# A change to a kernel

A Trainium2 kernel in Tile. Each change is traced through the code before it is run; then its result is given, and at the end why.

## The inputs

From the reference program:

~~~python
D_MODEL = 1024
BATCH = 1
SEQ = 1024
DEPTH = 1
CHUNK = 64
D_MIX = D_MODEL
N_GROUPS = 4
GW = D_MIX // N_GROUPS
HEAD_DIM = 64
N_HEADS_GROUP = GW // HEAD_DIM
ATTN_LEFT_CHUNKS = 8
N_BAND = ATTN_LEFT_CHUNKS + 1
REL_CLIP = 256
ATTN_SCALE = HEAD_DIM ** -0.5
NEG_INF = -1e30
RWKV_W_RANK = 32
RWKV_A_RANK = 32
RWKV_G_RANK = 64
RWKV_GN_EPS = HEAD_DIM * 1e-5
LRU_CONV = 4
LRU_C = 8.0
LRU_BLOCKS = N_HEADS_GROUP
LRU_BLOCK_DIM = GW // LRU_BLOCKS
ATTN_COLS = 3 * GW
HGRN_COLS = 4 * GW
RWKV_COLS = 3 * GW + RWKV_W_RANK + RWKV_A_RANK + RWKV_G_RANK
LRU_COLS = 2 * GW
D_IN = ATTN_COLS + HGRN_COLS + RWKV_COLS + LRU_COLS
MLP_HIDDEN = 4 * D_MODEL
RMS_EPS = 1e-6
kernel_name = 'hybrid_chunk_causal_block'
~~~

The reference program's inputs, by name, type and shape:

~~~text
x: float32 [1, 1024, 1024]
norm_mix_pre: float32 [1, 1024]
norm_mix_post: float32 [1, 1024]
norm_mlp_pre: float32 [1, 1024]
norm_mlp_post: float32 [1, 1024]
w_in: float32 [1, 1024, 3200]
w_out: float32 [1, 1024, 1024]
attn_rel_bias: float32 [1, 4, 513]
hgrn_lb_logits: float32 [1, 256]
hgrn_norm: float32 [1, 256]
rwkv_mu: float32 [1, 896]
rwkv_w0: float32 [1, 256]
rwkv_w2: float32 [1, 32, 256]
rwkv_a0: float32 [1, 256]
rwkv_a2: float32 [1, 32, 256]
rwkv_g2: float32 [1, 64, 256]
rwkv_k_k: float32 [1, 256]
rwkv_k_a: float32 [1, 256]
rwkv_r_k: float32 [1, 4, 64]
rwkv_ln_w: float32 [1, 256]
rwkv_ln_b: float32 [1, 256]
lru_conv_w: float32 [1, 4, 256]
lru_conv_b: float32 [1, 256]
lru_wa: float32 [1, 4, 64, 64]
lru_ba: float32 [1, 256]
lru_wx: float32 [1, 4, 64, 64]
lru_bx: float32 [1, 256]
lru_lambda: float32 [1, 256]
mlp_w1: float32 [1, 1024, 4096]
mlp_w2: float32 [1, 4096, 1024]
~~~

## The kernel

This version passes the check below. Parts that the changes do not touch are left out, as marked.

~~~python
import math
from contextlib import ExitStack
import concourse.bass as bass
import concourse.tile as tile
from concourse import mybir
from concourse._compat import with_exitstack
F32 = mybir.dt.float32
F32R = mybir.dt.float32r
BF16 = mybir.dt.bfloat16
I32 = mybir.dt.int32
AF = mybir.ActivationFunctionType
ALU = mybir.AluOpType
AX = mybir.AxisListType
MULT, ADD, SUB, MAX, MIN = ALU.mult, ALU.add, ALU.subtract, ALU.max, ALU.min
PSUM = bass.MemoryType.PSUM
DRAM = bass.MemoryType.DRAM
P = 128
D = 1024
SEQ = 1024
TH = 512
NK = 8
NHID = 32
NA, NB, NC, ND = 18, 11, 5, 5
PB = {"fm": 2, "pa": 2, "py": 1, "pb": 2, "ph": 1}
CH = 64
RMS_EPS = 1e-6
GN_EPS = 64 * 1e-5
GELU_C = math.sqrt(2.0 / math.pi)
DECAY_C = math.exp(-0.5)
PRIO_UP = 400
NFILL = 3
NWR, NHL, NHO, NS1, NHL2, NY = 4, 6, 4, 4, 3, 4
GROUPS = (1, 3, 4, 4, 4)
ORDER = ("RALH", "RHAL")
PRIO = {"p1": 700, "R0": 0, "A0": 0, "L0": 0, "H0": 0, "R1": 200, "A1": 0, "L1": 200, "H1": 0}
LEVELS = (32, 16, 8, 4, 2, 1)
VEC = {}
_n = 0
for _name, _w in (("g_pre", 8), ("g_mlp", 8), ("mu", 7), ("w0", 2), ("a0", 2), ("k_k", 2), ("k_a", 2),
                  ("cw", 8), ("cb", 2), ("ba", 2), ("bx", 2), ("lam", 2)):
    VEC[_name] = _n
    _n += _w
NVEC = _n
W_LO, W_K, W_R, W_V = 2560, 2048, 1792, 2304
H_Q, H_F, H_I, H_G = 768, 1024, 1280, 1536
A_Q, A_K, A_V = 0, 256, 512
L_X, L_G = 2688, 2944
def win_groups():
    fm = [W_LO, W_K, W_K + P, W_R, W_R + P, W_V, W_V + P, H_F, H_F + P, H_Q, H_Q + P]
    out = [(c, P) for c in fm]
    out += [(H_I, 256), (H_G, 256)]
    out += [(c, P) for c in (A_K, A_K + P, A_Q, A_Q + P)]
    out += [(A_V, 256)]
    out += [(c, P) for c in (L_X, L_X + P, L_G, L_G + P)]
    return out
@with_exitstack
def body(ctx: ExitStack, tc: tile.TileContext, A: dict, out: bass.AP, dbg=None, stop_after=None):
    nc = tc.nc
    V, S, G, T = nc.vector, nc.scalar, nc.gpsimd, nc.tensor
    const = ctx.enter_context(tc.tile_pool(name="const", bufs=1))
    dram = ctx.enter_context(tc.tile_pool(name="dram", bufs=1, space=DRAM))
    small = ctx.enter_context(tc.tile_pool(name="small", bufs=2))
    uid = [0]
    def nm(base):
        uid[0] += 1
        return f"{base}_{uid[0]}"
    def bank(name, tag="pa"):
        return psp.tile([P, 512], F32, tag=tag, name=nm(name), bufs=PB[tag])
    def load(name, shape, pool=const):
        t = pool.tile(shape, F32, tag=name, name=name)
        nc.sync.dma_start(t[:], A[name])
        return t
    vecs = const.tile([P, NVEC], F32, tag="vecs", name="vecs")
    ident = const.tile([P, P], F32, tag="ident", name="ident")
    ones = const.tile([P, P], F32, tag="ones", name="ones")
    G.memset(ones[:], 1.0)
    bcol = const.tile([P, 4], F32, tag="bcol", name="bcol")
# ... lines 78 to 81 left out
    warm = const.tile([P, 1], F32, tag="warm", name="warm")
    S.activation(warm[:], bcol[:, 0:1], AF.Sqrt)
    B_EPS, B_LN, B_4EPS, B_GN = (bcol[:, i:i + 1] for i in range(4))
    def vec(name, i=0):
        c = VEC[name] + i
        return vecs[:, c:c + 1]
    consts = {}
    def load_consts():
# ... lines 90 to 95 left out
        lm8 = keep.tile([P, 6 * CH], mybir.dt.uint8, tag="lm8", name="lm8")
        V.tensor_copy(lm8[:], lm)
        consts["lmask"] = lm8
        om = keep.tile([P, 25], F32, tag="om", name="om")
        V.tensor_scalar(om[:, 0:7], vecs[:, VEC["mu"]:VEC["mu"] + 7], -1.0, 1.0, MULT, ADD)
        V.tensor_scalar(om[:, 9:11], vecs[:, VEC["k_k"]:VEC["k_k"] + 2], -1.0, None, MULT)
        for i, name in ((13, "bx"), (15, "k_k"), (17, "k_a"), (21, "w0"), (23, "a0")):
            V.tensor_scalar(om[:, i:i + 2], vecs[:, VEC[name]:VEC[name] + 2], 0.5, None, MULT)
        V.tensor_scalar(om[:, 19:21], om[:, 17:19], -1.0, 1.0, MULT, ADD)
        consts["om"] = om
    def wload(src, eng=None):
        wp = wpool[0]
        raw = wp.tile([P, 1024], F32, tag="wr", name=nm("wr"), bufs=2)
        nc.sync.dma_start(raw[:], src)
        hi = wp.tile([P, 1024], F32R, tag="wh", name=nm("wh"))
        S.copy(hi[:], raw[:])
        lo = wp.tile([P, 1024], F32R, tag="wl", name=nm("wl"))
        (eng or G).tensor_tensor(lo[:], raw[:], hi[:].bitcast(F32), SUB)
        return hi, lo
    def split(eng_lo, hi, lo, src, scale=None):
        S.copy(hi, src)
        eng_lo.tensor_tensor(lo, src, hi.bitcast(F32), SUB)
    part1 = ctx.enter_context(ExitStack())
    wpool = [part1.enter_context(tc.tile_pool(name="wp", bufs=2))]
    psp_ = ctx.enter_context(ExitStack())
    psp = psp_.enter_context(tc.tile_pool(name="psp", bufs=1, space=PSUM))
    hp = part1.enter_context(tc.tile_pool(name="hp", bufs=8))
    ma = part1.enter_context(tc.tile_pool(name="ma", bufs=2))
    right = ctx.enter_context(ExitStack())
    keep = right.enter_context(tc.tile_pool(name="keep", bufs=1, side="right"))
    mx = right.enter_context(tc.tile_pool(name="mx", bufs=2, side="right"))
    def u(name, dt=F32):
        return ma.tile([P, 512], dt, tag="ua", name=nm(name), bufs=NA)
    def u3(name, w, dt=F32):
        return ma.tile([P, 512 // w, w], dt, tag="ua", name=nm(name), bufs=NA)
    def ub(name, dt=F32):
        return mx.tile([P, 512], dt, tag="ub", name=nm(name), bufs=NB)
    def uc(name, dt=F32):
        return mx.tile([P, 512], dt, tag="uc", name=nm(name), bufs=NC)
    def ud(name, dt=F32):
        return mx.tile([P, 512], dt, tag="ud", name=nm(name), bufs=ND)
    def ud3(name, w, dt=F32):
        return mx.tile([P, 512 // w, w], dt, tag="ud", name=nm(name), bufs=ND)
    def ub3(name, w, dt=F32):
        return mx.tile([P, 512 // w, w], dt, tag="ub", name=nm(name), bufs=NB)
    def w4(name, shape):
        return mx.tile(shape, F32, tag="w4", name=nm(name), bufs=2)
    early = {}
    lastc = keep.tile([P, 7], F32, name="lastc")
    cum_dummy = None
    x3c = [keep.tile([P, 3], F32, name=f"x3c{j}") for j in range(2)]
    hlast = [keep.tile([P, 1], F32, name=f"hlast{j}") for j in range(2)]
    kk = [keep.tile([P, SEQ], F32, name=f"kk{j}") for j in range(2)]
    vv = keep.tile([P, NK, 256], F32, name="vv")
    sp8 = keep.tile([P, 4], F32, name="sp8")
    zqs = [keep.tile([P, 4, 2, CH], F32, name=f"zq{i}") for i in range(2)]
    rs1 = keep.tile([P, 4], F32, name="rs1")
    hS = [keep.tile([P, CH], F32, name=f"hS{j}") for j in range(2)]
# ... lines 154 to 158 left out
    x1d = dram.tile([SEQ, D], F32, name="x1d")
    mixd = [dram.tile([NK, P, TH], F32, name=f"mixd{i}") for i in range(2)]
    def norm_split(hf, xs, rb):
        hs = []
        for k in range(NK):
            h = xs(k)
            V.scalar_tensor_tensor(h[:], h[:], vec("g_pre", k), rb[:], MULT, MULT)
            hi = hp.tile([P, TH], F32R, tag="hh", name=nm("hh"))
            lo = hp.tile([P, TH], F32R, tag="hl", name=nm("hl"), bufs=10)
            split(V, hi[:], lo[:], h[:])
            hs.append((hi, lo))
        return hs
    def xload(hf, k):
        h = hp.tile([P, TH], F32, tag="hl", name=nm("xT"), bufs=10)
        nc.sync.dma_start(h[:], A["xT"][:, k, hf * TH:(hf + 1) * TH])
        return h
    def inv_rms(pss, rs):
        S.activation(rs[:], pss, AF.Sqrt, bias=B_EPS, scale=1.0 / D)
        V.reciprocal(rs[:], rs[:])
    def spread(rs):
        rb = bank("rb", "fm")
        for t in range(4):
            dg = small.tile([P, P], F32, tag="pdg", name=nm("pdg"))
            V.tensor_scalar(dg[:], ident[:], rs[:, t:t + 1], None, MULT)
            T.matmul(rb[:, t * P:(t + 1) * P], ones[:], dg[:], start=True, stop=True)
        return rb
    def prep0():
        xs, sqs = [], []
# ... lines 187 to 200 left out
        rs = small.tile([P, 4], F32, tag="prs", name=nm("prs"))
# ... lines 202 to 205 left out
    def stats1():
        ss = small.tile([P, 4], F32, tag="prs", name=nm("prs"))
        for t in range(4):
            xt = wpool[0].tile([P, 1024], F32, tag="wr", name=nm("xsq"), bufs=2)
            nc.sync.dma_start(xt[:], A["x"][TH + t * P:TH + (t + 1) * P, :])
            S.activation(xt[:], xt[:], AF.Square, accum_out=ss[:, t:t + 1])
        inv_rms(ss[:], rs1)
    def prep1():
        xs = {k: xload(1, k) for k in range(2)}
        def get(k):
            h = xs[k]
            if k > 0 and k + 1 < NK:
                xs[k + 1] = xload(1, k + 1)
            return h
        return norm_split(1, get, spread(rs1))
    def proj_fm(hs, col):
        wh, wl = early.pop(col) if col in early else wload(wsrc[col][0])
        ps = bank("fm", "fm")
        for k in range(NK):
            hi, lo = hs[k]
            ks = slice(k * P, (k + 1) * P)
            T.matmul(ps[:], wh[:, ks], hi[:], start=(k == 0), stop=False)
            T.matmul(ps[:], wh[:, ks], lo[:], start=False, stop=False)
            T.matmul(ps[:], wl[:, ks], hi[:], start=False, stop=(k == NK - 1))
        return ps
# ... lines 231 to 246 left out
    def mask(i):
        return consts["masks"][:, i * P:(i + 1) * P]
    def c3(ap, t=CH):
        return ap.rearrange("p (c t) -> p c t", t=t)
    rw_state = {}
    def rwkv_shift(hf, ps, j, name):
        om = consts["om"]
        tmp = u("shtmp")
        S.activation(tmp[:], ps[:], AF.Identity, scale=om[:, j:j + 1])
        xs = u(name)
        V.scalar_tensor_tensor(xs[:, 1:TH], ps[:, 0:TH - 1], vec("mu", j), tmp[:, 1:TH], MULT, ADD)
        if hf == 0:
            V.tensor_copy(xs[:, 0:1], tmp[:, 0:1])
            V.tensor_copy(lastc[:, j:j + 1], ps[:, TH - 1:TH])
        else:
            V.scalar_tensor_tensor(xs[:, 0:1], lastc[:, j:j + 1], vec("mu", j), tmp[:, 0:1], MULT, ADD)
        return xs
    def rwkv(hf, hs):
# ... lines 265 to 272 left out
        al, be, kt, rt, vt = [], [], [], [], []
        pbon = bank("pbon")
        lam = small.tile([P, 2, 8], F32, tag="lam", name=nm("lam"))
        for j in range(2):
# ... lines 277 to 287 left out
            E = u("E")
# ... lines 289 to 307 left out
            n2 = small.tile([P, 8], F32, tag="n2", name=nm("n2"))
# ... lines 309 to 341 left out
        bon = small.tile([P, 16], F32, tag="bon", name=nm("bon"))
        S.copy(bon[:], pbon[:, 0:16])
        def prod(lh, rh, uu, p, name):
            ps = bank(name)
            for i in range(2):
                for j in range(2):
                    q = i * 2 + j
                    tsl = slice((2 * uu + i) * P, (2 * uu + i + 1) * P)
                    T.matmul(ps[:, q * P:(q + 1) * P], lh[j][64 * p:64 * p + 64, tsl],
                             rh[j][64 * p:64 * p + 64, tsl], start=True, stop=True)
            return ps[:].rearrange("p (n t) -> p n t", t=P)
# ... lines 353 to 363 left out
        d1 = dram.tile([64, 32, 32], F32, tag="d1", name=nm("d1"), bufs=2)
        d2 = dram.tile([2, 64, 32, 32], F32, tag="d2", name=nm("d2"), bufs=2)
# ... lines 366 to 371 left out
        X = u3("X", 16)
# ... lines 373 to 389 left out
        XT = w4("XT", [P, 16, CH])
# ... lines 391 to 410 left out
        p2 = bank("p2")
# ... lines 412 to 420 left out
        st = small.tile([P, 16, 6], F32, tag="st", name=nm("st"), bufs=1)
        mv = small.tile([P, 16, 2], F32, tag="mv", name=nm("mv"), bufs=1)
        for uu in range(2):
            for i in range(2):
# ... lines 425 to 445 left out
                Rs = mx.tile([P, 256], F32, tag="Rs", name=nm("Rs"), bufs=2)
                Us = mx.tile([P, 256], F32, tag="Us", name=nm("Us"), bufs=2)
# ... lines 448 to 451 left out
                for cc in range(2):
# ... lines 453 to 462 left out
                    if Sbd is not None:
# ... lines 464 to 468 left out
                        SL = mx.tile([P, 2, P], F32, tag="SL", name=nm("SL"), bufs=1)
# ... lines 470 to 486 left out
                    Sn = mx.tile([P, 2, P], F32, tag="Sbd", name=nm("Sbd"), bufs=2)
# ... lines 488 to 506 left out
        rstd = small.tile([P, 16], F32, tag="grs", name=nm("grs"), bufs=1)
# ... lines 508 to 533 left out
    def to_mix(y, hf, f0, tile2k, ptag):
        for j in range(2):
            pm = bank("pm", ptag)
            for t in range(4):
                T.transpose(pm[:, t * P:(t + 1) * P], y[t // 2][:, t % 2, j * P:(j + 1) * P], ident[:])
            m = tile2k("mx")
            S.copy(m[:], pm[:])
            nc.sync.dma_start(mixd[hf][f0 + j], m[:])
    def hgrn(hf, hs):
        lmask = consts["lmask"][:]
        fq, pfs = [], []
        kp = mx.tile([P, 2, 512], F32, tag="kp", name=nm("kp"), bufs=1)
# ... lines 546 to 579 left out
        for j in range(2):
# ... lines 581 to 619 left out
            dots = small.tile([P, 4, 2], F32, tag="dots", name=nm("dots"))
# ... lines 621 to 623 left out
            lamz = small.tile([P, 8], F32, tag="lamz", name=nm("lamz"))
# ... lines 625 to 668 left out
            ms = small.tile([P, 8], F32, tag="hms", name=nm("hms"))
# ... lines 670 to 683 left out
    def attention(hf, hs):
# ... lines 685 to 697 left out
        for h in range(4):
# ... lines 699 to 701 left out
            bias = mx.tile([P, 640], F32, tag="bias", name=nm("bias"), bufs=1)
            nc.sync.dma_start(bias[:], A["abias"][h])
            for t in range(4):
# ... lines 705 to 709 left out
                sc = mx.tile([P, 640], F32, tag="sc", name=nm("sc"), bufs=2)
                stat = small.tile([P, 4], F32, tag="stat", name=nm("stat"), bufs=4)
# ... lines 712 to 724 left out
                pt = mx.tile([P, 5, P], F32, tag="pt", name=nm("pt"), bufs=2)
# ... lines 726 to 743 left out
    def lru_setup():
        lam = vecs[:, VEC["lam"]:VEC["lam"] + 2]
        w = [keep.tile([P, 2], F32, name=f"lw{i}") for i in range(4)]
# ... lines 747 to 761 left out
    def lru(hf, hs):
        om = consts["om"]
        st = []
        cvp = mx.tile([P, 2, TH], F32, tag="cvp", name=nm("cvp"), bufs=1)
        for j in range(2):
# ... lines 767 to 777 left out
            for i in range(2):
# ... lines 779 to 781 left out
                if i == 0:
                    e = uc("le")
                    V.tensor_scalar(e[:], pg[:], vec("ba", j), 0.0, ADD, MIN)
                    S.activation(e[:], e[:], AF.Exp)
                    S.activation(g[:], pg[:], AF.Abs, bias=vec("ba", j))
                    S.activation(g[:], g[:], AF.Tanh, scale=0.5)
                    V.scalar_tensor_tensor(g[:], g[:], 1.0, e[:], ADD, MULT)
                else:
                    S.activation(g[:], pg[:], AF.Tanh, scale=0.5, bias=om[:, 13 + j:14 + j])
                pgs.append(g)
            gr, gi = pgs
            V.scalar_tensor_tensor(gi[:], gi[:], 1.0, cv, ADD, MULT)
            th = uc("lth")
            S.activation(th[:], gr[:], AF.Tanh, scale=sp8[:, j:j + 1])
            a = gr
            S.activation(a[:], gr[:], AF.Exp, scale=sp8[:, 2 + j:3 + j])
            S.activation(cv, a[:], AF.Square)
            V.scalar_tensor_tensor(cv, cv, 1.0, th[:], ADD, MULT)
            st.append((a, gi, cv))
        S.activation(cvp[:], cvp[:], AF.Sqrt, scale=0.25)
        for j in range(2):
            a, gi, sq = st[j]
            V.tensor_tensor(gi[:], gi[:], sq, MULT)
            V.tensor_tensor_scan(sq, a[:], gi[:], 0.0 if hf == 0 else hlast[j][:], MULT, ADD)
            if hf == 0:
                G.tensor_copy(hlast[j][:], sq[:, TH - 1:TH])
        for j in range(2):
            pg = proj_fm(hs, L_G + j * P)
            a, w, hh = st[j]
            S.activation(w[:], pg[:], AF.Square)
            V.tensor_scalar(w[:], w[:], GELU_C * 0.044715, GELU_C, MULT, ADD)
            V.tensor_tensor(w[:], w[:], pg[:], MULT)
# ... lines 814 to 818 left out
            nc.sync.dma_start(mixd[hf][6 + j], hh)
    gm = []
    def out_load(hf):
        mhl = []
        for k in range(NK):
            m = hp.tile([P, TH], F32, tag="hl", name=nm("mraw"), bufs=10)
            nc.sync.dma_start(m[:], mixd[hf][k])
            hi = hp.tile([P, TH], F32R, tag="hh", name=nm("mh"))
            lo = hp.tile([P, TH], F32R, tag="hl", name=nm("ml"), bufs=10)
            split(V, hi[:], lo[:], m[:])
            mhl.append((hi, lo))
        return mhl
    def out_mm(hf, mhl):
        if hf == 0:
            for n in range(2):
                gm.append(u("gpost"))
                nc.sync.dma_start(gm[n][:], A["gpost"][:, n * 512:(n + 1) * 512])
        ss = small.tile([P, 4, 2], F32, tag="oss", name=nm("oss"))
        ys = {}
        for n in range(2):
            pss = [bank("po", "fm" if t < 2 else "pa") for t in range(4)]
            for k2 in range(4):
                wh, wl = wload(A["wout"][n, k2], V if hf else G)
                for t in range(4):
                    for c in range(2):
                        k = 2 * k2 + c
                        hi, lo = mhl[k]
                        tsl = slice(t * P, (t + 1) * P)
                        cs = slice(c * 512, (c + 1) * 512)
                        T.matmul(pss[t][:], hi[:, tsl], wh[:, cs], start=(k == 0), stop=False)
                        T.matmul(pss[t][:], hi[:, tsl], wl[:, cs], start=False, stop=False)
                        T.matmul(pss[t][:], lo[:, tsl], wh[:, cs], start=False, stop=(k == NK - 1))
            for t in range(4):
                y = u("yo")
                S.activation(y[:], pss[t][:], AF.Square, accum_out=ss[:, t, n:n + 1])
                if n == 0:
                    V.tensor_copy(y[:], pss[t][:])
                ys[t, n] = (y, y if n == 0 else pss[t])
        return ys, ss
    def residual(hf, ys, ss):
        rs = small.tile([P, 4], F32, tag="ors", name=nm("ors"))
        V.tensor_tensor(rs[:], ss[:, :, 0], ss[:, :, 1], ADD)
        inv_rms(rs[:], rs)
        s2 = small.tile([P, 4, 2], F32, tag="oss", name=nm("oss"))
        for t in range(4):
            r = slice(hf * TH + t * P, hf * TH + (t + 1) * P)
            for n in (1, 0):
                ns = slice(n * 512, (n + 1) * 512)
                y, src = ys[t, n]
                xt = u("xres")
                nc.sync.dma_start(xt[:], A["x"][r, ns])
                V.scalar_tensor_tensor(y[:], src[:], rs[:, t:t + 1], gm[n][:], MULT, MULT)
                (V if n else G).tensor_tensor(y[:], y[:], xt[:], ADD)
                nc.sync.dma_start(x1d[r, ns], y[:])
                S.activation(xt[:], y[:], AF.Square, accum_out=s2[:, t, n:n + 1])
        r2 = small.tile([P, 4], F32, tag="mrs", name=nm("mrs"))
        V.tensor_tensor(r2[:], s2[:, :, 0], s2[:, :, 1], ADD)
        inv_rms(r2[:], r2)
        for t in range(4):
            for n in range(2):
                y = ys[t, n][0]
                if n:
                    V.tensor_scalar(y[:], y[:], r2[:, t:t + 1], None, MULT)
                else:
                    S.mul(y[:], y[:], r2[:, t:t + 1])
    def part2():
        right.close()
        pw1 = ctx.enter_context(tc.tile_pool(name="pw1", bufs=1, side="right", reuse_waits="tile"))
        ctx2 = ctx.enter_context(ExitStack())
        pb0 = ctx2.enter_context(tc.tile_pool(name="pb0", bufs=1, side="right", reuse_waits="tile"))
        raw0_ = ctx2.enter_context(ExitStack())
        praw0 = raw0_.enter_context(tc.tile_pool(name="praw0", bufs=1, side="right", reuse_waits="tile"))
        raw0 = [praw0.tile([P, TH], F32, name=f"raw0{k}") for k in range(NK)]
        B1 = [(pb0.tile([P, TH], F32R, name=f"b1h{k}"), pb0.tile([P, TH], F32R, name=f"b1l{k}")) for k in range(NK)]
        def raw(name):
            return pw1.tile([P, 1024], F32, tag="wr", name=nm(name), bufs=NWR)
        nhl = [0]
        hl2 = []
        def hl(name):
            nhl[0] += 1
            if hl2 and nhl[0] % (NHL + NHL2) >= NHL:
                t = hl2[0].tile([P, 2, 512], F32R, tag="hl2", name=nm(name), bufs=NHL2)
            else:
                t = pw1.tile([P, 2, 512], F32R, tag="hl", name=nm(name), bufs=NHL)
            return t
        def parts(src, name, eng):
            t = hl(name)
            S.copy(t[:, 0, :], src)
            eng.tensor_tensor(t[:, 1, :], src, t[:, 0, :].bitcast(F32), SUB)
            return t[:, 0, :], t[:, 1, :]
        hd = [dram.tile([2, P, SEQ], F32, name=f"hd{p}") for p in range(NHID // 2)]
        def mm1(ps, w, b, start, stop):
            wh, wl = w
            for k in range(4):
                ks = slice(k * P, (k + 1) * P)
                bh, bl = b[k]
                T.matmul(ps[:], wh[:, ks], bh[:], start=(start and k == 0), stop=False, skip_group_check=True)
                T.matmul(ps[:], wh[:, ks], bl[:], start=False, stop=False, skip_group_check=True)
                T.matmul(ps[:], wl[:, ks], bh[:], start=False, stop=(stop and k == 3), skip_group_check=True)
        def relu2(dst, src):
            S.activation(dst, src, AF.Relu)
            S.activation(dst, dst, AF.Square)
        def ho(name):
            return pw1.tile([P, 512], F32, tag="ho", name=nm(name), bufs=NHO)
        def put(p, i, j, h):
            nc.sync.dma_start(hd[p][i, :, j * 512:(j + 1) * 512], h[:])
        def up_first(p):
            r0 = raw("w1")
            nc.sync.dma_start(r0[:], A["w1"][2 * p])
            w = [parts(r0[:, i * 512:(i + 1) * 512], "w11", G) for i in range(2)]
            a = bankm("pa_")
            mm1(a, w[0], B1[0:4], True, True)
            s1 = pw1.tile([P, 512], F32, tag="s1", name=nm("s1"), bufs=NS1)
            S.copy(s1[:], a[:])
            return r0, a, s1, w[1]
        def up_c11(p, a, w):
            mm1(a, w, B1[4:8], False, True)
            h = ho("ho")
            S.activation(h[:], a[:], AF.Relu)
            V.scalar_tensor_tensor(h[:], a[:], 0.0, h[:], MAX, MULT)
            put(p, 0, 0, h)
        def up_rest(p, r0, a, s1, w12, Bt):
            B22, T1, T2, T3, T4 = Bt
            r1 = raw("w1")
            nc.sync.dma_start(r1[:], A["w1"][2 * p + 1])
            A11, A12, A21, A22 = r0[:, 0:512], r0[:, 512:], r1[:, 0:512], r1[:, 512:]
            sa = psc.tile([P, 512], F32, tag="sa", name=nm("sa"), bufs=2)
            G.tensor_tensor(sa[:], A21, A22, ADD)
            c = bankm("pc_")
            mm1(c, parts(sa[:], "s1", G), T1, True, True)
            s5 = psc.tile([P, 512], F32, tag="s5", name=nm("s5"), bufs=2)
            S.copy(s5[:], c[:])
            V.tensor_tensor(sa[:], sa[:], A11, SUB)
            b = bankm("pb_")
            mm1(b, parts(sa[:], "s2", G), T2, True, True)
            s6 = psc.tile([P, 512], F32, tag="s6", name=nm("s6"), bufs=2)
            V.tensor_tensor(s6[:], s1[:], b[:], ADD)
            V.tensor_tensor(A21, A11, A21, SUB)
            d = bankm("pd_")
            mm1(d, parts(A21, "s3", G), T3, True, True)
            V.tensor_tensor(s5[:], s5[:], d[:], ADD)
            if p >= NFILL:
                up_c11(p, a, w12)
            V.tensor_tensor(A12, A12, sa[:], SUB)
            mm1(c, parts(A12, "s4", V), B22, False, True)
            h = ho("ho")
            V.tensor_tensor(h[:], s6[:], c[:], ADD)
            relu2(h[:], h[:])
            put(p, 0, 1, h)
            mm1(d, parts(A22, "w22", V), T4, False, True)
            for j, z in enumerate((d, s5)):
                h = ho("ho")
                V.tensor_tensor(h[:], s6[:], z[:], ADD)
                relu2(h[:], h[:])
                put(p, 1, j, h)
# ... lines 974 to 976 left out
        def h2t(ys, k, newbank):
            ps = newbank("h2")
            for t in range(4):
                T.transpose(ps[:, t * P:(t + 1) * P], ys[t, k // 4][0][:, (k % 4) * P:(k % 4 + 1) * P], ident[:])
            return ps
        for k in range(NK):
            ps = h2t(y0, k, lambda n: bank(n, "pb"))
            S.mul(raw0[k][:], ps[:], vec("g_mlp", k))
            S.copy(B1[k][0][:], raw0[k][:])
            V.scalar_tensor_tensor(B1[k][1][:], ps[:], vec("g_mlp", k), B1[k][0][:].bitcast(F32), MULT, SUB)
        y1, ss1 = out_mm(1, m1)
        residual(1, y1, ss1)
        psp_.close()
        ps2 = ctx.enter_context(tc.tile_pool(name="ps2", bufs=1, space=PSUM, reuse_waits="tile"))
        def bankm(name):
            return ps2.tile([P, 512], F32, tag="m", name=nm(name), bufs=8)
        fst = []
        def fill(p):
            fst.append(up_first(p))
            up_c11(p, fst[p][1], fst[p][3])
        with tc.high_priority(offset=PRIO_UP):
            for p in range(NFILL):
                fill(p)
        part1.close()
        pb1_ = ctx2.enter_context(ExitStack())
        pb1 = pb1_.enter_context(tc.tile_pool(name="pb1", bufs=1, reuse_waits="tile"))
        raw1_ = pb1_.enter_context(ExitStack())
        praw1 = raw1_.enter_context(tc.tile_pool(name="praw1", bufs=1, reuse_waits="tile"))
        raw1 = [praw1.tile([P, TH], F32, name=f"raw1{k}") for k in range(NK)]
        Bt = [[(pb1.tile([P, TH], F32R, name=f"bt{i}h{k}"), pb1.tile([P, TH], F32R, name=f"bt{i}l{k}"))
               for k in range(4)] for i in range(5)]
        def bsplit(i, k, src, eng):
            split(eng, Bt[i][k][0][:], Bt[i][k][1][:], src)
        for k in range(4):
            g0, g1 = vec("g_mlp", k), vec("g_mlp", k + 4)
            b12, b22 = raw1[k][:], raw1[k + 4][:]
            b11, b21 = raw0[k][:], raw0[k + 4][:]
            pt = h2t(y1, k, bankm)
            S.mul(b12, pt[:], g0)
            V.scalar_tensor_tensor(b11, pt[:], g0, b11, MULT, SUB)
            bsplit(1, k, b11, V)
            pt = h2t(y1, k + 4, bankm)
            S.mul(b22, pt[:], g1)
            V.scalar_tensor_tensor(b11, pt[:], g1, b11, MULT, SUB)
            bsplit(2, k, b11, G)
        for k in range(4):
            b12, b22 = raw1[k][:], raw1[k + 4][:]
            b11, b21 = raw0[k][:], raw0[k + 4][:]
            G.tensor_tensor(b12, b22, b12, SUB)
            bsplit(3, k, b12, V)
            bsplit(0, k, b22, G)
            V.tensor_tensor(b11, b21, b11, SUB)
            bsplit(4, k, b11, V)
        raw1_.close()
        raw0_.close()
        psc = pb1_.enter_context(tc.tile_pool(name="psc", bufs=1, reuse_waits="tile"))
        for p in range(NHID // 2):
            if p < NFILL:
                up_rest(p, *fst[p], Bt)
            else:
                up_rest(p, *up_first(p), Bt)
        ctx2.close()
        p2 = ctx.enter_context(tc.tile_pool(name="p2", bufs=1, reuse_waits="tile"))
        hl2.append(p2)
        acc = [[p2.tile([P, 512], F32, name=f"acc{i}{t}") for t in range(4)] for i in range(7)]
        nraw = [0]
        def raw2(name):
            i = nraw[0] // 4 % (NY + 1)
            nraw[0] += 1
            if i == 0:
                return raw(name)
            return p2.tile([P, 1024], F32, tag="wr2", name=nm(name), bufs=4 * NY)
        def tsum(name):
            return p2.tile([P, 512], F32, tag="ts", name=nm(name), bufs=8)
        def group(g, ps_, last):
            ab = []
            for p in ps_:
                a0, a1, b0, b1 = (raw2(n) for n in ("ha", "ha", "wb", "wb"))
                nc.sync.dma_start(a0[:], hd[p][0])
                nc.sync.dma_start(a1[:], hd[p][1])
                nc.sync.dma_start(b0[:], A["w2"][2 * p])
                nc.sync.dma_start(b1[:], A["w2"][2 * p + 1])
                lo, hi = slice(0, 512), slice(512, 1024)
                ab.append(dict(A11=a0[:, lo], A21=a0[:, hi], A12=a1[:, lo], A22=a1[:, hi],
                               B11=b0[:, lo], B12=b0[:, hi], B21=b1[:, lo], B22=b1[:, hi]))
            def tt(eng, q, o, x, y, op):
                if o not in q:
                    q[o] = tsum(o)[:]
                eng.tensor_tensor(q[o], q[x], q[y], op)
            order = (0, 1, 4, 5, 2, 6, 3) if last else (0, 4, 5, 6, 1, 2, 3)
            for i in order:
                banks = [bankm("q") for _ in range(4)]
                for n, (p, q) in enumerate(zip(ps_, ab)):
                    if i == 4:
                        tt(V, q, "S", "A21", "A22", ADD)
                        tt(V, q, "T", "B12", "B11", SUB)
                    elif i == 5:
                        tt(V, q, "S", "S", "A11", SUB)
                        tt(V, q, "T", "B22", "T", SUB)
                    elif i == 6:
                        tt(V, q, "A21", "A11", "A21", SUB)
                        tt(V, q, "B12", "B22", "B12", SUB)
                    elif i == 2:
                        tt(V, q, "S", "A12", "S", SUB)
                    elif i == 3:
                        tt(V, q, "T", "B21", "T", SUB)
                    x, y = (("A11", "B11"), ("A12", "B21"), ("S", "B22"), ("A22", "T"), ("S", "T"), ("S", "T"),
                            ("A21", "B12"))[i]
                    ah, al = parts(q[x], "a2", G)
                    bh, bl = parts(q[y], "b2", ENGB[i])
                    for t in range(4):
                        tsl = slice(t * P, (t + 1) * P)
                        o = banks[t][:]
                        T.matmul(o, ah[:, tsl], bh, start=(n == 0), stop=False, skip_group_check=True)
                        T.matmul(o, ah[:, tsl], bl, start=False, stop=False, skip_group_check=True)
                        T.matmul(o, al[:, tsl], bh, start=False, stop=(n == len(ps_) - 1), skip_group_check=True)
                for t in range(4):
                    if g == 0:
                        S.copy(acc[i][t][:], banks[t][:])
                    else:
                        V.tensor_tensor(acc[i][t][:], acc[i][t][:], banks[t][:], ADD)
                if last:
                    finish(i)
        def add(t, o, x, y):
            V.tensor_tensor(acc[o][t][:], acc[x][t][:], acc[y][t][:], ADD)
        gmt = []
        def finish(i):
            if i == 0:
                m = raw("gmlp")
                nc.sync.dma_start(m[:], A["gmlp"])
                gmt.append(m)
            for t in range(4):
                if i == 1:
                    add(t, 1, 0, 1)
                elif i == 4:
                    pass
                elif i == 5:
                    add(t, 5, 5, 0)
                    add(t, 0, 5, 4)
                elif i == 2:
                    add(t, 2, 0, 2)
                    rows_out(t, acc[1][t], acc[2][t])
                elif i == 6:
                    add(t, 4, 6, 0)
                    add(t, 5, 5, 6)
                elif i == 3:
                    add(t, 3, 3, 5)
                    rows_out(4 + t, acc[3][t], acc[4][t])
        def rows_out(t, c0, c1):
            r = slice(t * P, (t + 1) * P)
            gm = gmt[0]
            ss = small.tile([P, 4], F32, tag="fss", name=nm("fss"), bufs=4)
            xt = raw("x1r")
            nc.sync.dma_start(xt[:], x1d[r, :])
            for n, c in ((1, c1), (0, c0)):
                ns = slice(n * 512, (n + 1) * 512)
                junk = tsum("junk")
                S.activation(junk[:], c[:], AF.Square, accum_out=ss[:, n:n + 1])
                V.tensor_tensor(c[:], c[:], gm[:, ns], MULT)
            V.tensor_tensor(ss[:, 2:3], ss[:, 0:1], ss[:, 1:2], ADD)
            S.activation(ss[:, 3:4], ss[:, 2:3], AF.Sqrt, bias=B_EPS, scale=1.0 / D)
            V.reciprocal(ss[:, 3:4], ss[:, 3:4])
            for n, c in ((1, c1), (0, c0)):
                ns = slice(n * 512, (n + 1) * 512)
                V.scalar_tensor_tensor(c[:], c[:], ss[:, 3:4], xt[:, ns], MULT, ADD)
                nc.sync.dma_start(out[r, ns], c[:])
        ENGB = (G, G, V, V, V, G, V)
        p = 0
        for g, n in enumerate(GROUPS):
            group(g, range(p, p + n), g == len(GROUPS) - 1)
            p += n
    def early_by(n):
        return tc.high_priority(offset=n) if n else ExitStack()
    for hf in range(2):
        if hf == 0:
# ... lines 1152 to 1154 left out
            for zq in zqs:
                G.memset(zq[:], 0.0)
        else:
            with early_by(PRIO["p1"]):
                hs = prep1()
# ... lines 1160 to 1167 left out
def pack(inputs):
# ... lines 1169 to 1175 left out
    tiles = []
    for c, w in win_groups():
        per = 1024 // w
        blk = w_in[:, c:c + w].reshape(NK // per, per, P, w).transpose(0, 2, 1, 3).reshape(NK // per, P, 1024)
        tiles.append(blk)
    a["win"] = np.concatenate(tiles, 0)
    fm = lambda v: v.reshape(-1, P).T
# ... lines 1183 to 1189 left out
    a["ident"] = np.eye(P, dtype=np.float32)
    t = np.arange(TH)
    a["cmask"] = np.broadcast_to((t % CH != 0).astype(np.float32), (P, TH))
    s_, t_ = np.meshgrid(np.arange(P), np.arange(P), indexing="ij")
    same = s_ // CH == t_ // CH
# ... lines 1195 to 1197 left out
    for h in LEVELS:
        m = (s_ // (2 * h) == t_ // (2 * h)) & (s_ % (2 * h) < h)
        lm.append(m.reshape(P, P // (2 * h), 2, h)[:, :, 1, :].reshape(P, CH))
    a["lmask"] = np.concatenate(lm, 1).astype(np.float32)
    half = np.zeros((P, 2), np.float32)
# ... lines 1203 to 1214 left out
    g = np.zeros((P, 4, P), np.float32)
    for i, nme in enumerate(("lru_wa", "lru_wx")):
        w = f[nme][0]
        for j in range(2):
# ... lines 1219 to 1221 left out
    rel = np.clip(np.arange(640)[None, :] - 512 - np.arange(P)[:, None], -256, 256) + 256
    ab = f["attn_rel_bias"][0][:, rel]
    ab[:, :CH, 576:] = -1e30
    ab[:, CH:, :CH] = -1e30
    a["abias"] = ab
    a["wout"] = f["w_out"][0].reshape(4, 2, P, 2, 512).transpose(3, 0, 2, 1, 4).reshape(2, 4, P, 1024)
    a["w1"] = f["mlp_w1"][0].reshape(NK, P, NHID, P).transpose(2, 1, 0, 3).reshape(NHID, P, 1024)
# ... lines 1229 to 1231 left out
def kernel(**inputs):
    import concourse.bacc as bacc
    from concourse.bass_utils import run_bass_kernel_spmd
    a = pack(inputs)
    nc = bacc.Bacc("TRN2", target_bir_lowering=False, num_devices=1)
    aps = {k: nc.dram_tensor(f"in_{k}_dram", v.shape, mybir.dt.from_np(v.dtype), kind="ExternalInput").ap()
           for k, v in a.items()}
    o = nc.dram_tensor("out_0_dram", (SEQ, D), F32, kind="ExternalOutput").ap()
    with tile.TileContext(nc) as tc:
        body(tc, aps, o)
    r = run_bass_kernel_spmd(nc, [{f"in_{k}_dram": v for k, v in a.items()}], core_ids=[0])
    return r.results[0]["out_0_dram"].reshape(1, SEQ, D)
~~~

## The check

Each version is built for the chip and then run in the instruction-level simulator with its race detector on. The run must end, and the outputs must be finite and agree with the reference within bounds. A version can fail by a data race, a semaphore race, a deadlock, NaN or inf, wrong values, a read of memory that it has not written, or a refusal by the build. The simulator fills memory that was never written with NaN and refuses most reads of bytes that still belong to an earlier tile. Tile gives a tile its slot at its first write; tiles of one tag take their slots in the order in which the code first writes them, while other ready work may be reordered; a deadlock over slots is found when the kernel is built. The race detector takes semaphore waits and drains, with what follows from them, as order. Queue order serves between TensorE's matmuls and transposes, except in the row-tile case below; on another engine it does not order a compute instruction's write after an earlier compute instruction's read, whatever the distance. It also counts as data races, when nothing orders them, two engines on one PSUM bank and 32-partition quadrant, reads included; two matmuls from different row tiles of one tiling mode into one bank and quadrant; and two Pool instructions in which different Q7 cores both read or both write the same 16 partitions, the cores being counted from each operand's start partition. A wait on an engine's compute instruction covers its earlier compute instructions. Most reads of SBUF or PSUM bytes last written under another tensor's name are refused, padding included.

## Change 1, to the kernel above

~~~diff
--- before.py
+++ after.py
@@ -29,8 +29,8 @@
 DECAY_C = math.exp(-0.5)
 PRIO_UP = 400
 NFILL = 3
-NWR, NHL, NHO, NS1, NHL2, NY = 4, 6, 4, 4, 3, 4
-GROUPS = (1, 3, 4, 4, 4)
+NWR, NHL, NHO, NS1, NHL2, NY = 5, 6, 2, 4, 3, 4
+GROUPS = (1, 3, 4, 4, 3)
 ORDER = ("RALH", "RHAL")
 PRIO = {"p1": 700, "R0": 0, "A0": 0, "L0": 0, "H0": 0, "R1": 200, "A1": 0, "L1": 200, "H1": 0}
 LEVELS = (32, 16, 8, 4, 2, 1)
@@ -860,13 +860,18 @@
         V.tensor_tensor(rs[:], ss[:, :, 0], ss[:, :, 1], ADD)
         inv_rms(rs[:], rs)
         s2 = small.tile([P, 4, 2], F32, tag="oss", name=nm("oss"))
+        xs = {}
+        for t in range(4):
+            for n in (1, 0):
+                xt = u("xres")
+                nc.sync.dma_start(xt[:], A["x"][hf * TH + t * P:hf * TH + (t + 1) * P, n * 512:(n + 1) * 512])
+                xs[t, n] = xt
         for t in range(4):
             r = slice(hf * TH + t * P, hf * TH + (t + 1) * P)
             for n in (1, 0):
                 ns = slice(n * 512, (n + 1) * 512)
                 y, src = ys[t, n]
-                xt = u("xres")
-                nc.sync.dma_start(xt[:], A["x"][r, ns])
+                xt = xs[t, n]
                 V.scalar_tensor_tensor(y[:], src[:], rs[:, t:t + 1], gm[n][:], MULT, MULT)
                 (V if n else G).tensor_tensor(y[:], y[:], xt[:], ADD)
                 nc.sync.dma_start(x1d[r, ns], y[:])
@@ -948,15 +953,18 @@
             mm1(c, parts(sa[:], "s1", G), T1, True, True)
             s5 = psc.tile([P, 512], F32, tag="s5", name=nm("s5"), bufs=2)
             S.copy(s5[:], c[:])
+            yield
             V.tensor_tensor(sa[:], sa[:], A11, SUB)
             b = bankm("pb_")
             mm1(b, parts(sa[:], "s2", G), T2, True, True)
             s6 = psc.tile([P, 512], F32, tag="s6", name=nm("s6"), bufs=2)
             V.tensor_tensor(s6[:], s1[:], b[:], ADD)
+            yield
             V.tensor_tensor(A21, A11, A21, SUB)
             d = bankm("pd_")
             mm1(d, parts(A21, "s3", G), T3, True, True)
             V.tensor_tensor(s5[:], s5[:], d[:], ADD)
+            yield
             if p >= NFILL:
                 up_c11(p, a, w12)
             V.tensor_tensor(A12, A12, sa[:], SUB)
@@ -965,6 +973,7 @@
             V.tensor_tensor(h[:], s6[:], c[:], ADD)
             relu2(h[:], h[:])
             put(p, 0, 1, h)
+            yield
             mm1(d, parts(A22, "w22", V), T4, False, True)
             for j, z in enumerate((d, s5)):
                 h = ho("ho")
@@ -1004,69 +1013,80 @@
         praw1 = raw1_.enter_context(tc.tile_pool(name="praw1", bufs=1, reuse_waits="tile"))
         raw1 = [praw1.tile([P, TH], F32, name=f"raw1{k}") for k in range(NK)]
         Bt = [[(pb1.tile([P, TH], F32R, name=f"bt{i}h{k}"), pb1.tile([P, TH], F32R, name=f"bt{i}l{k}"))
-               for k in range(4)] for i in range(5)]
+               for k in range(4)] for i in (1, 2, 3, 0, 4)]
+        Bt.insert(0, Bt.pop(3))
         def bsplit(i, k, src, eng):
             split(eng, Bt[i][k][0][:], Bt[i][k][1][:], src)
-        for k in range(4):
-            g0, g1 = vec("g_mlp", k), vec("g_mlp", k + 4)
-            b12, b22 = raw1[k][:], raw1[k + 4][:]
-            b11, b21 = raw0[k][:], raw0[k + 4][:]
+        kh = range(4)
+        b12, b22 = [z[:] for z in raw1[0:4]], [z[:] for z in raw1[4:8]]
+        b11, b21 = [z[:] for z in raw0[0:4]], [z[:] for z in raw0[4:8]]
+        for k in kh:
             pt = h2t(y1, k, bankm)
-            S.mul(b12, pt[:], g0)
-            V.scalar_tensor_tensor(b11, pt[:], g0, b11, MULT, SUB)
-            bsplit(1, k, b11, V)
+            V.scalar_tensor_tensor(b11[k], pt[:], vec("g_mlp", k), b11[k], MULT, SUB)
+            bsplit(1, k, b11[k], V if k % 2 else G)
+            S.mul(b12[k], pt[:], vec("g_mlp", k))
+        for k in kh:
             pt = h2t(y1, k + 4, bankm)
-            S.mul(b22, pt[:], g1)
-            V.scalar_tensor_tensor(b11, pt[:], g1, b11, MULT, SUB)
-            bsplit(2, k, b11, G)
-        for k in range(4):
-            b12, b22 = raw1[k][:], raw1[k + 4][:]
-            b11, b21 = raw0[k][:], raw0[k + 4][:]
-            G.tensor_tensor(b12, b22, b12, SUB)
-            bsplit(3, k, b12, V)
-            bsplit(0, k, b22, G)
-            V.tensor_tensor(b11, b21, b11, SUB)
-            bsplit(4, k, b11, V)
+            V.scalar_tensor_tensor(b11[k], pt[:], vec("g_mlp", k + 4), b11[k], MULT, SUB)
+            bsplit(2, k, b11[k], V if k % 2 else G)
+            S.mul(b22[k], pt[:], vec("g_mlp", k + 4))
+        for k in kh:
+            V.tensor_tensor(b12[k], b22[k], b12[k], SUB)
+            bsplit(3, k, b12[k], V if k % 2 else G)
+        for k in kh:
+            bsplit(0, k, b22[k], V if k % 2 else G)
+        for k in kh:
+            V.tensor_tensor(b11[k], b21[k], b11[k], SUB)
+            bsplit(4, k, b11[k], V if k % 2 else G)
         raw1_.close()
         raw0_.close()
         psc = pb1_.enter_context(tc.tile_pool(name="psc", bufs=1, reuse_waits="tile"))
-        for p in range(NHID // 2):
-            if p < NFILL:
-                up_rest(p, *fst[p], Bt)
-            else:
-                up_rest(p, *up_first(p), Bt)
+        gens = [up_rest(p, *fst[p], Bt) for p in range(2)]
+        while gens:
+            for x in list(gens):
+                if next(x, 1):
+                    gens.remove(x)
+        for p in range(2, NHID // 2):
+            for _ in up_rest(p, *(fst[p] if p < NFILL else up_first(p)), Bt):
+                pass
         ctx2.close()
-        p2 = ctx.enter_context(tc.tile_pool(name="p2", bufs=1, reuse_waits="tile"))
-        hl2.append(p2)
-        acc = [[p2.tile([P, 512], F32, name=f"acc{i}{t}") for t in range(4)] for i in range(7)]
+        p2s, p2h, p2r, p2a = (ctx.enter_context(tc.tile_pool(name=f"p2{x}", bufs=1, reuse_waits="tile"))
+                              for x in "shra")
+        hl2.append(p2h)
+        acc = [[p2a.tile([P, 512], F32, name=f"acc{i}{t}") for t in range(4)] for i in range(7)]
         nraw = [0]
         def raw2(name):
             i = nraw[0] // 4 % (NY + 1)
             nraw[0] += 1
             if i == 0:
                 return raw(name)
-            return p2.tile([P, 1024], F32, tag="wr2", name=nm(name), bufs=4 * NY)
+            return p2r.tile([P, 1024], F32, tag="wr2", name=nm(name), bufs=4 * NY)
         def tsum(name):
-            return p2.tile([P, 512], F32, tag="ts", name=nm(name), bufs=8)
+            return p2s.tile([P, 512], F32, tag="ts", name=nm(name), bufs=8)
+        def load4(p):
+            a0, a1, b0, b1 = (raw2(n) for n in ("ha", "ha", "wb", "wb"))
+            nc.sync.dma_start(a0[:], hd[p][0])
+            nc.sync.dma_start(a1[:], hd[p][1])
+            nc.sync.dma_start(b0[:], A["w2"][2 * p])
+            nc.sync.dma_start(b1[:], A["w2"][2 * p + 1])
+            lo, hi = slice(0, 512), slice(512, 1024)
+            return dict(A11=a0[:, lo], A21=a0[:, hi], A12=a1[:, lo], A22=a1[:, hi],
+                        B11=b0[:, lo], B12=b0[:, hi], B21=b1[:, lo], B22=b1[:, hi])
+        def mm2(o, x, y, t, start, stop):
+            (ah, al), (bh, bl) = x, y
+            tsl = slice(t * P, (t + 1) * P)
+            T.matmul(o[:], ah[:, tsl], bh, start=start, stop=False, skip_group_check=True)
+            T.matmul(o[:], ah[:, tsl], bl, start=False, stop=False, skip_group_check=True)
+            T.matmul(o[:], al[:, tsl], bh, start=False, stop=stop, skip_group_check=True)
+        def tt(eng, q, o, x, y, op):
+            if o not in q:
+                q[o] = tsum(o)[:]
+            eng.tensor_tensor(q[o], q[x], q[y], op)
         def group(g, ps_, last):
-            ab = []
-            for p in ps_:
-                a0, a1, b0, b1 = (raw2(n) for n in ("ha", "ha", "wb", "wb"))
-                nc.sync.dma_start(a0[:], hd[p][0])
-                nc.sync.dma_start(a1[:], hd[p][1])
-                nc.sync.dma_start(b0[:], A["w2"][2 * p])
-                nc.sync.dma_start(b1[:], A["w2"][2 * p + 1])
-                lo, hi = slice(0, 512), slice(512, 1024)
-                ab.append(dict(A11=a0[:, lo], A21=a0[:, hi], A12=a1[:, lo], A22=a1[:, hi],
-                               B11=b0[:, lo], B12=b0[:, hi], B21=b1[:, lo], B22=b1[:, hi]))
-            def tt(eng, q, o, x, y, op):
-                if o not in q:
-                    q[o] = tsum(o)[:]
-                eng.tensor_tensor(q[o], q[x], q[y], op)
-            order = (0, 1, 4, 5, 2, 6, 3) if last else (0, 4, 5, 6, 1, 2, 3)
-            for i in order:
+            ab = [load4(p) for p in ps_]
+            for i in (0, 1, 4, 5, 2, 6, 3) if last else (0, 4, 5, 6, 1, 2, 3):
                 banks = [bankm("q") for _ in range(4)]
-                for n, (p, q) in enumerate(zip(ps_, ab)):
+                for n, q in enumerate(ab):
                     if i == 4:
                         tt(V, q, "S", "A21", "A22", ADD)
                         tt(V, q, "T", "B12", "B11", SUB)
@@ -1082,69 +1102,56 @@
                         tt(V, q, "T", "B21", "T", SUB)
                     x, y = (("A11", "B11"), ("A12", "B21"), ("S", "B22"), ("A22", "T"), ("S", "T"), ("S", "T"),
                             ("A21", "B12"))[i]
-                    ah, al = parts(q[x], "a2", G)
-                    bh, bl = parts(q[y], "b2", ENGB[i])
+                    x, y = parts(q[x], "a2", G), parts(q[y], "b2", ENGB[i])
                     for t in range(4):
-                        tsl = slice(t * P, (t + 1) * P)
-                        o = banks[t][:]
-                        T.matmul(o, ah[:, tsl], bh, start=(n == 0), stop=False, skip_group_check=True)
-                        T.matmul(o, ah[:, tsl], bl, start=False, stop=False, skip_group_check=True)
-                        T.matmul(o, al[:, tsl], bh, start=False, stop=(n == len(ps_) - 1), skip_group_check=True)
+                        mm2(banks[t], x, y, t, n == 0, n == len(ab) - 1)
                 for t in range(4):
                     if g == 0:
                         S.copy(acc[i][t][:], banks[t][:])
                     else:
                         V.tensor_tensor(acc[i][t][:], acc[i][t][:], banks[t][:], ADD)
                 if last:
-                    finish(i)
-        def add(t, o, x, y):
-            V.tensor_tensor(acc[o][t][:], acc[x][t][:], acc[y][t][:], ADD)
-        gmt = []
-        def finish(i):
-            if i == 0:
-                m = raw("gmlp")
-                nc.sync.dma_start(m[:], A["gmlp"])
-                gmt.append(m)
-            for t in range(4):
-                if i == 1:
-                    add(t, 1, 0, 1)
-                elif i == 4:
-                    pass
-                elif i == 5:
-                    add(t, 5, 5, 0)
-                    add(t, 0, 5, 4)
-                elif i == 2:
-                    add(t, 2, 0, 2)
-                    rows_out(t, acc[1][t], acc[2][t])
-                elif i == 6:
-                    add(t, 4, 6, 0)
-                    add(t, 5, 5, 6)
-                elif i == 3:
-                    add(t, 3, 3, 5)
-                    rows_out(4 + t, acc[3][t], acc[4][t])
-        def rows_out(t, c0, c1):
-            r = slice(t * P, (t + 1) * P)
-            gm = gmt[0]
-            ss = small.tile([P, 4], F32, tag="fss", name=nm("fss"), bufs=4)
-            xt = raw("x1r")
-            nc.sync.dma_start(xt[:], x1d[r, :])
-            for n, c in ((1, c1), (0, c0)):
-                ns = slice(n * 512, (n + 1) * 512)
-                junk = tsum("junk")
-                S.activation(junk[:], c[:], AF.Square, accum_out=ss[:, n:n + 1])
-                V.tensor_tensor(c[:], c[:], gm[:, ns], MULT)
-            V.tensor_tensor(ss[:, 2:3], ss[:, 0:1], ss[:, 1:2], ADD)
-            S.activation(ss[:, 3:4], ss[:, 2:3], AF.Sqrt, bias=B_EPS, scale=1.0 / D)
-            V.reciprocal(ss[:, 3:4], ss[:, 3:4])
-            for n, c in ((1, c1), (0, c0)):
-                ns = slice(n * 512, (n + 1) * 512)
-                V.scalar_tensor_tensor(c[:], c[:], ss[:, 3:4], xt[:, ns], MULT, ADD)
-                nc.sync.dma_start(out[r, ns], c[:])
+                    for t in range(4):
+                        for o, x, y in SUMS[i]:
+                            G.tensor_tensor(acc[o][t][:], acc[x][t][:], acc[y][t][:], ADD)
+        SUMS = ((), ((1, 0, 1),), ((2, 0, 2),), ((3, 3, 5),), (), ((5, 5, 0), (0, 5, 4)), ((4, 6, 0), (5, 5, 6)))
+        CIJ = ((1, 2), (3, 4))
+        def rest(p):
+            q = load4(p)
+            gm = raw("gmlp")
+            nc.sync.dma_start(gm[:], A["gmlp"])
+            b = [[parts(q[f"B{k + 1}{j + 1}"], "b2", G) for k in range(2)] for j in range(2)]
+            for i in range(2):
+                a = [parts(q[f"A{i + 1}{k + 1}"], "a2", V) for k in range(2)]
+                for t in range(4):
+                    r = slice((4 * i + t) * P, (4 * i + t + 1) * P)
+                    ss = small.tile([P, 4], F32, tag="fss", name=nm("fss"), bufs=4)
+                    xt = [tsum("x1r") for _ in range(2)]
+                    for j in range(2):
+                        nc.sync.dma_start(xt[j][:], x1d[r, j * 512:(j + 1) * 512])
+                    for j in range(2):
+                        c = acc[CIJ[i][j]][t]
+                        o = bankm("q")
+                        for k in range(2):
+                            mm2(o, a[k], b[j][k], t, k == 0, k == 1)
+                        V.tensor_tensor(c[:], c[:], o[:], ADD)
+                        junk = tsum("junk")
+                        S.activation(junk[:], c[:], AF.Square, accum_out=ss[:, j:j + 1])
+                        G.tensor_tensor(c[:], c[:], gm[:, j * 512:(j + 1) * 512], MULT)
+                    V.tensor_tensor(ss[:, 2:3], ss[:, 0:1], ss[:, 1:2], ADD)
+                    S.activation(ss[:, 3:4], ss[:, 2:3], AF.Sqrt, bias=B_EPS, scale=1.0 / D)
+                    V.reciprocal(ss[:, 3:4], ss[:, 3:4])
+                    for j in range(2):
+                        c = acc[CIJ[i][j]][t]
+                        ns = slice(j * 512, (j + 1) * 512)
+                        V.scalar_tensor_tensor(c[:], c[:], ss[:, 3:4], xt[j][:], MULT, ADD)
+                        nc.sync.dma_start(out[r, ns], c[:])
         ENGB = (G, G, V, V, V, G, V)
         p = 0
         for g, n in enumerate(GROUPS):
             group(g, range(p, p + n), g == len(GROUPS) - 1)
             p += n
+        rest(p)
     def early_by(n):
         return tc.high_priority(offset=n) if n else ExitStack()
     for hf in range(2):
~~~

### Trace

1. The diff in order.
 - Constants: NWR 4→5, NHO 4→2, and the last entry of GROUPS 4→3.
 - `residual`: eight `xres` tiles (tag `ua`) are loaded ahead.
 - `up_rest`: four `yield`s are added, so it becomes a generator.
 - `Bt`: allocated in order 1,2,3,0,4 and permuted. The B-side sums are regrouped into five loops, with engines alternating V/G.
 - Driver: pairs 0 and 1 are interleaved, the rest run singly.
 - `p2` is split into p2s, p2h, p2r, p2a.
 - `load4`, `mm2` and `tt` are hoisted.
 - `finish`/`rows_out` become `SUMS` on G plus `rest(p)`, which does pair 15 with plain products and the output norm.

2. Space. In pw1, wr goes from 16 to 20 KiB and ho from 8 to 4 KiB; hl (24) and s1 (8) stay, so 56 before and after. The p2 pools hold ts 16, hl2 12, wr2 64 and acc 56, which is 148, the same sum as the single pool. pb1 keeps 40 tiles of 2 KiB. There is no growth.

3. Residual: do eight early `xres` tiles fit NA=18? Live in `ua` at that point are `gpost` ×2 and `yo` ×8 (t 0..3, n 0..1), then `xres` ×8, 18 exactly. The last tile takes the last slot. For hf=1, `y0` holds 8 more, but its readers, the `h2t(y0, k, ...)` transposes, precede `out_mm(1, m1)` in the code. They need only `pb` banks and B1/raw0, so y0 is freed without help from the xs loads. With y0, gm and y1 the count is 2+8+8=18, and the xs then take y0's slots. The residual(0) call is among lines left out (974 to 976 or near); `y0` is first used in part2, after the mixers. Mixer tiles of `ua` would only be earlier tiles awaiting their own readers. Slices `hf * TH + t * P` and `n * 512` match the old `r`, `ns`. Each xs tile is read by the ADD and then overwritten by Square, both on the same tile as before.

4. Generators. `next(x, 1)` returns None at a yield and 1 when exhausted; `if next(x, 1)` therefore removes a generator only after its last segment ran. `list(gens)` protects the iteration. `*fst[p]` gives r0, a, s1, w12, four values matching the signature. `psc` is opened before the first `next`.

5. Slots for the interleave.
 - wr: r0 for pairs 0,1,2 plus r1 for pairs 0,1 is five, with NWR=5. Pair 2's r1 waits for the release of pair 0's r0, whose last reader is in pair 0's fourth segment, earlier in the code.
 - `sa`, `s5`, `s6`: two each, two pairs live.
 - s1: three held plus pair 3's, against 4.
 - Banks: c0,c1,b0,b1,d0,d1 is six of 8; pairs 0..2 had `up_c11` in `fill`, so their `a` is free.
 - For pair 3 and on: a, c, b, d.
 - hl: in `up_rest`, every `parts` result is consumed by the next `mm1`, except w12 from pair 3 on. It is held while s1, s2, s3 rotate, and 6 slots suffice.
 - ho with 2: each h is written, squared and put before another is needed, so no holder waits on a later h.

6. `Bt` permutation: the list is [1,2,3,0,4]; `Bt.pop(3)` is set 0, inserted at 0, giving [0,1,2,3,4]. The names still agree with the index.

7. B sums. Old: b12=g·pt; b11=g·pt−b11 → split 1; b22=g1·pt'; b11=g1·pt'−b11 → split 2; b12=b22−b12 → 3; b22 → 0; b11=b21−b11 → 4. The new loops keep each dependence for fixed k: b11 goes through loop 1, loop 2 and loop 5; b12 is written in loop 1 and changed in loop 3 after loop 2 wrote b22. Values are equal. Every G operand is SBUF (`b11[k]`, `b12[k]`, `b22[k]`, Bt); PSUM `pt` is read only by V and S, one PSUM operand each.

8. Could raw1 or Bt deadlock against y1? pb1 and praw1 lie over the closed part1 pools, where y1 still awaits transposes, and all of y1's n=1 tiles are read up to k=7. A new tile's first write may thus wait on transposes later in the code. Those need eight `pt` banks in all, k 0..3 and 4..7, and `bufs=8` supplies them; the fill's `a` banks are freed by `up_c11`. The transposes themselves depend on none of the raw1 or Bt writes. The count is the same in both orders, so no cycle forms.

9. Pairs: 1+3+4+4+3=15, so `rest(15)` completes 16. Group starts are 0,1,4,8,12. `raw2` takes wr when the load number is a multiple of 5: pairs 0,5,10,15. So `load4(15)` takes four wr tiles and `raw("gmlp")` a fifth, 5 of 5. Pair 10's tiles end with group 3, and nothing else in `rest` asks for wr, because x1r now uses tsum. wr2: at most four pairs, 16 tiles, 4*NY=16.

10. hl in `rest`: b makes four tiles held to the end, a makes two per i, eight in total. The `hl` choice is a cycle of nine (6 hl + 3 hl2), so eight consecutive calls need no slot still held by another of them. ts: two x1r and two junk per t, against 8. x1r of step t waits only for groups' S/T and earlier steps. fss: 4 small slots, one per t.

11. Algebra. `SUMS` reproduces the removed adds: 1→(1,0,1), 5→(5,5,0),(0,5,4), 2→(2,0,2), 6→(4,6,0),(5,5,6), 3→(3,3,5). With order 0,1,4,5,2,6,3, acc0 is read for C11 before index 5 overwrites it, and acc4 is read at 5 before 6 overwrites it. `SUMS` and `ENGB` are bound before `group` is called.
 In `rest`, C_ij gains Σ_k A_ik·B_kj: `b[j][k]` holds B(k+1)(j+1), a[k] holds A(i+1)(k+1), CIJ is 1,2 / 3,4, and rows are (4i+t)·P, as the old `rows_out(t…)` and `rows_out(4 + t…)`.
 Start is set only at k=0's first matmul and stop at k=1's last. In `mm2` only the first takes `start`. By the Trainium skill's PSUM page, the first matmul of the group clears the written bits and the others add; each o is its own bank.

12. `x, y = parts(q[x], ...), parts(q[y], ENGB[i])` evaluates the keys before rebinding. Norm: Square reads c after the add and before `G.tensor_tensor(c, c, gm)`; Tile tracks that write-after-read across S and G. Both ss columns are written before 2:3 is formed. xt halves come from `x1d`, written in `residual`. `G` never touches `o`, which matters since GpSimd has no PSUM port, as the PSUM page of the Trainium skill states.

13. Weighing. No fault was met. The tightest places are the 18 `ua` tiles in `residual` and the five wr tiles in `rest`. Each fills its tag exactly, with earlier holders freed by earlier code. The riskiest new access is the early `xres` load for hf=1 into y0's slots, closed by the `h2t(y0, k, ...)` loop standing before `out_mm(1, m1)`. The residue of doubt is the left-out lines that call residual(0). The forecast is that the version passes.

Verdict before the run: it passes the check (chance of passing: 86 in 100).

### Result

The version passed the check.

## Why change 1 passed

A near version deadlocked:

~~~text
DeadlockException: Deadlock detected!
Tile w1_1227_6962 (needed by I-6963, InstDMACopy from kernel.py::948) is waiting for a slot of tag 'wr' of pool 'pw1' (bufs=4); all of that tag's slots are held by w1_1196_6657, w1_1202_6696, w1_1208_6735, w1_1222_6940.
If the tiles on a line above must be live at the same time, raise bufs= for their tag or give some of them another tag.
  line 1246, in kernel: with tile.TileContext(nc) as tc:
~~~

From that version to this one:

~~~diff
--- before.py
+++ after.py
@@ -30,5 +30,5 @@
 PRIO_UP = 400
 NFILL = 3
-NWR, NHL, NHO, NS1, NHL2, NY = 4, 6, 4, 4, 3, 4
+NWR, NHL, NHO, NS1, NHL2, NY = 5, 6, 2, 4, 3, 4
 GROUPS = (1, 3, 4, 4, 3)
 ORDER = ("RALH", "RHAL")
@@ -1127,6 +1127,7 @@
                     r = slice((4 * i + t) * P, (4 * i + t + 1) * P)
                     ss = small.tile([P, 4], F32, tag="fss", name=nm("fss"), bufs=4)
-                    xt = raw("x1r")
-                    nc.sync.dma_start(xt[:], x1d[r, :])
+                    xt = [tsum("x1r") for _ in range(2)]
+                    for j in range(2):
+                        nc.sync.dma_start(xt[j][:], x1d[r, j * 512:(j + 1) * 512])
                     for j in range(2):
                         c = acc[CIJ[i][j]][t]
@@ -1144,5 +1145,5 @@
                         c = acc[CIJ[i][j]][t]
                         ns = slice(j * 512, (j + 1) * 512)
-                        V.scalar_tensor_tensor(c[:], c[:], ss[:, 3:4], xt[:, ns], MULT, ADD)
+                        V.scalar_tensor_tensor(c[:], c[:], ss[:, 3:4], xt[j][:], MULT, ADD)
                         nc.sync.dma_start(out[r, ns], c[:])
         ENGB = (G, G, V, V, V, G, V)
~~~

The place most likely to break is the interleave of pairs 0 and 1. `fill` leaves three `r0` tiles in tag `wr`. Each generator then takes an `r1` before its first `yield`, so pair 1's `r1` is asked for while pair 0 still needs its own two tiles: 3 + 2 = 5, and `NWR` is 5.

The near version has 4. Its message lists four holders, which fit the three `r0` and pair 0's `r1`; the waiting tile is pair 1's `r1`: its number, 1227, is five above the fourth holder's, 1222, and pair 0's first segment names five tiles (`r1`, `sa`, `c`, the `s1` parts and `s5`).

Pair 0 cannot run ahead to free a slot. Its `parts(sa[:], "s2", G)` comes after pair 1's `parts(sa[:], "s1", G)` in tag `hl`, and pair 1's needs `A21` and `A22` from the missing tile. Pair 2's `r0` waits for a later `up_rest`.

The deciding rule comes from the task's account of Tile: tiles of one tag are first written in code order, and the build finds a slot deadlock. The kernel before the change ran each `up_rest` to its end before the next, so it needed 3 + 1 = 4.

`NHO` at 2 gives back the 4 KiB that the fifth `wr` tile takes. The move of `x1r` to `tsum` keeps `rest` at four loads plus `gmlp`, five; whether `raw("x1r")` would fail with five slots is not run.

On a chip. No chip run of this version is shown, and a pass in the simulator leaves that open.

The trace in hindsight. Step 5 decided it: three `r0` plus two `r1`, "is five, with NWR=5". The near version's four holders and one waiter confirm that count. Step 13 names the five `wr` tiles in `rest` among the tightest places and the early `xres` load as the riskiest, but leaves out the equally full interleave that the near run shows to be critical. Step 3 rested partly on left-out lines, where `residual(0)` is called. Step 8 dismissed a cycle through `pt` banks and part1 space by a count and not by a full walk. The pass settles both doubts for the build and the simulator.

To carry over. When generators interleave bodies that ran one after another, recount each tag at the first `yield`, including tiles filled earlier for bodies not yet started, and check whether tag order lets the older body run ahead and free a slot.
